# A change to a kernel

A Trainium2 kernel in raw Bass. Each change is traced through the code before it is run; then its result is given, and at the end why.

## The inputs

From the reference program:

~~~python
D_MODEL = 1024
BATCH = 1
SEQ = 2048
DEPTH = 2
DEC_BATCH = 8
DEC_SEQ = 1
PAST_LEN = 2048
PAGE_SIZE = 128
D_MIX = D_MODEL
A_HEADS = 8
A_KV_HEADS = 2
A_HEAD_DIM = 64
A_GROUP = A_HEADS // A_KV_HEADS
A_WIDTH = A_HEADS * A_HEAD_DIM
KV_WIDTH = A_KV_HEADS * A_HEAD_DIM
WINDOW = 128
BLOCK = 128
ROPE_THETA = 10000.0
B_WIDTH = D_MIX // 4
B_HEAD_DIM = 64
B_HEADS = B_WIDTH // B_HEAD_DIM
DECAY_LORA = 32
AAA_LORA = 32
B_SHIFT = 3 * B_WIDTH + DECAY_LORA + AAA_LORA
LNX_EPS = 1e-5 * 8 ** 2
C_WIDTH = D_MIX - A_WIDTH - B_WIDTH
C_BLOCKS = 4
C_BLOCK_DIM = C_WIDTH // C_BLOCKS
CONV_W = 4
LRU_C = 8.0
EPS = 1e-6
IN_SIZES = (A_WIDTH, KV_WIDTH, KV_WIDTH, A_WIDTH, B_SHIFT, B_WIDTH, C_WIDTH, C_WIDTH)
P_IN = sum(IN_SIZES)
IN_OFFSETS = tuple(int(o) for o in np.cumsum(IN_SIZES)[:-1])
B_OFFSETS = (B_WIDTH, 2 * B_WIDTH, 3 * B_WIDTH, 3 * B_WIDTH + DECAY_LORA)
kernel_name = "hymba_swa_rwkv7_rglru_step"
~~~

The reference program's inputs, by name, type and shape:

~~~text
x_prompt: float32 [1, 2048, 1024]
x_sample: float32 [8, 1, 1024]
c_prompt: float32 [1, 1024]
c_sample: float32 [8, 1024]
cache_swa_k: float32 [2, 8, 128, 2, 64]
cache_swa_v: float32 [2, 8, 128, 2, 64]
state_rwkv_shift: float32 [2, 8, 832]
state_rwkv_wkv: float32 [2, 8, 4, 64, 64]
state_lru_conv: float32 [2, 8, 3, 256]
state_lru_h: float32 [2, 8, 256]
norm_pre: float32 [2, 1024]
norm_post: float32 [2, 1024]
w_mod: float32 [2, 1024, 3072]
b_mod: float32 [2, 3072]
w_in: float32 [2, 1024, 2880]
w_out: float32 [2, 1024, 1024]
attn_sinks: float32 [2, 8]
rwkv_mu: float32 [2, 832]
rwkv_w0: float32 [2, 256]
rwkv_w_up: float32 [2, 32, 256]
rwkv_a0: float32 [2, 256]
rwkv_a_up: float32 [2, 32, 256]
rwkv_k_k: float32 [2, 256]
rwkv_k_a: float32 [2, 256]
rwkv_r_k: float32 [2, 4, 64]
rwkv_lnx_w: float32 [2, 256]
rwkv_lnx_b: float32 [2, 256]
lru_conv_w: float32 [2, 4, 256]
lru_conv_b: float32 [2, 256]
lru_gate_a_w: float32 [2, 4, 64, 64]
lru_gate_a_b: float32 [2, 256]
lru_gate_x_w: float32 [2, 4, 64, 64]
lru_gate_x_b: float32 [2, 256]
lru_lambda: float32 [2, 256]
~~~

## The kernel

This version passes the check below. Parts that the changes do not touch are left out, as marked.

~~~python
from contextlib import ExitStack
import numpy as np
import concourse.bass as bass
from concourse import mybir
ALU = mybir.AluOpType
ACT = mybir.ActivationFunctionType
F32 = mybir.dt.float32
BF16 = mybir.dt.bfloat16
AX_X = mybir.AxisListType.X
P = 128
D = 1024
KC = D // P
SEQ = 2048
NT = SEQ // P
# ... lines 15 to 35 left out
C_R, C_K, C_V, C_WA, C_KA, C_Q, C_XC, C_VA, C_GB, C_GC, C_GA = (
# ... lines 37 to 51 left out
def DONE(n):
    return n + 2
def BEFORE(n):
    return n + 1
# ... lines 56 to 60 left out
    def start(self, n):
        self.k, self.base = 0, n * self.per
# ... lines 63 to 68 left out
def over(ap, axis, count):
    v = ap.unsqueeze(axis)
    shape = list(v.shape)
# ... lines 72 to 78 stand in the diff
 gbc_mm gbc_out ga_mm ga_copied ga_out
 rope_ready qT_mm qT_ready kT_ready
 s0_mm s1_mm neg0 neg1 es0 es1 exp0 exp1 pT0_mm pT1_mm pT0_act pT0_dve pT1_act pT1_dve pv_mm yA_tm yAT_mm yA_ready window_moved
 y_mm y_sums y_root yn_ready ynT_mm yB_ready ytm_ready
# ... lines 83 to 89 stand in the diff
POOL_SEMS = "x_root y_root o_root".split()
DVE_SEMS = [k for k in TILE_SEMS + list(TILE_STEPS) if k not in PE_SEMS + ACT_SEMS + POOL_SEMS]
PE_STEPS = """ssq_mm proj_mm perm_mm lora_mm kk_mm lru_mm bonus_mm sa_mm vb_mm sr_mm s_mm mean_mm var_mm pt_mm pv_mm o_mm
 ossq_mm""".split()
ACT_STEPS = """root silu tw sig w kknorm gates lru_exps lru_root exp yroot oroot""".split()
DVE_STEPS = """sq ms h proj xs u kksq bonus_in skk vdiag bonus qrows s_new sr y neg ysq lru_t var pd h_new pt ys osq oms""".split()
SAMPLE_SEMS = ("pe", "act", "dve", "x_s", "in_small", "kv_in", "stored")
def AT(step, l):
    steps = next(x for x in (PE_STEPS, ACT_STEPS, DVE_STEPS) if step in x)
    return l * len(steps) + steps.index(step) + 1
DCHUNKS = [(128 * j, 128) for j in range(6)] + [(C_WA, 64), (C_KA, 128)] + [(C_Q + 128 * j, 128) for j in range(4)] + \
    [(C_XC, 128), (C_XC + 128, 128), (C_VA, 128), (C_GB, 128), (C_GB + 128, 128), (C_GC, 128), (C_GC + 128, 128)] + \
    [(C_GA + 128 * j, 128) for j in range(4)]
DGROUPS = ((C_R, 512, (0, 1, 2, 3)), (C_V, 448, (4, 5, 6, 7)), (C_Q, 512, (8, 9, 10, 11)), (C_XC, 384, (12, 13, 14)),
# ... lines 104 to 108 left out
DVE_X = 11
POOL_T = 3
DVE_T, DVE_L, DVE_D = 23, 14, 50
def program(nc, d):
    with ExitStack() as ctx:
        def sb(name, shape, dt=F32):
            return ctx.enter_context(nc.sbuf_tensor(name, shape, dt))
# ... lines 116 to 134 left out
        hT = sb("hT", [P, 2, KC, P])
        stA = sb("stA", [P, 512])
        stB = sb("stB", [P, 512])
        qk = sb("qk", [P, 640])
        rope = sb("rope", [P, 64])
        pB = sb("pB", [P, 7, P + 1])
# ... lines 141 to 159 left out
        Ub = sb("Ub", [P, PAIRS, HD])
# ... lines 161 to 166 stand in the diff
        flag = sb("flag", [P, 1])
        xsT = sb("xsT", [P, KC, B])
# ... lines 169 to 189 left out
        L = {k: sem("l_" + k) for k in (
            "const", "prm", "win", "wout", "wmod0", "wmod1", "wmod2", "wmod3", "wmod4", "wmod5", "mod_mm", "modT_mm", "row_mm", "row_out", "silu_c", "mod_out", "gpc", "gp_mm",
            "gp_out", "sp1", "sp2", "sp3", "cleared", "settled", "padded", "cast", "state", "x_in", "rope_in", "xr_in", "y_out",
            "dve_t", "dve_x", "pool_t", "pool_x", "pool_w", "act_t", "dve_l", "act_l", "zeros", "layer_end", "dve_d")}
# ... lines 194 to 247 left out
        rowbuf = [hT[:, 0, 4 * b:4 * b + 4, :].rearrange("p k t -> p (k t)") for b in range(2)]
        PS = {k: ctx.enter_context(nc.psum_tensor(k, [P, 512], F32))
              for k in ("G0", "G1", "M0", "M1", "M2", "M3", "M4", "M5")}
        G0, G1, M0, M1, M2, M3, M4, M5 = PS["G0"], PS["G1"], PS["M0"], PS["M1"], PS["M2"], PS["M3"], PS["M4"], PS["M5"]
# ... lines 252 to 254 left out
        def _(sp):
            sp.sem_inc(L["y_out"], 16)
            sp.sem_inc(L["state"], 16)
# ... lines 258 to 261 left out
            for l in range(DEPTH):
                src = d["x_prompt"] if l == 0 else d["x_mid"]
# ... lines 264 to 271 stand in the diff
                    sp.wait_ge(s["y_mm"], DONE(n))
                    sp.dma_start(xr, rows(src, i)).then_inc(L["xr_in"], 16)
# ... lines 274 to 289 stand in the diff
                    sp.dma_start(out[l], carry, allow_slow_non_contiguous=out is d["shift_p"]).then_inc(L["state"], 16)
# ... lines 291 to 319 left out
        def _(pe):
            for name in PE_SEMS:
                pe.sem_inc(s[name], TILE_STEPS.get(name, 1))
            mm = nc.tensor.matmul
            def T(out, in_, rows=P):
                return nc.tensor.transpose(out, in_, ident[0:rows, 0:rows])
            def fill(out, H, col, width, ks):
                for k in ks:
                    last = mm(out[:, 0:width], H[:, k, :], Win[:, k, col:col + width], start=k == 0, stop=k == KC - 1)
                return last
            def channels(out, H, col, width):
                for k in range(KC):
                    last = mm(out[0:width, :], Win[:, k, col:col + width], H[:, k, :], start=k == 0, stop=k == KC - 1)
                return last
# ... lines 334 to 338 left out
            with pe.Fori(0, DEPTH) as l:
# ... lines 340 to 359 left out
                for k in range(KC):
                    last = mm((M1 if k < 4 else M2)[:, P * (k % 4):P * (k % 4) + P],
# ... lines 362 to 365 left out
                def x_lo(m):
                    pe.wait_ge(s["xn_ready"], DONE(m))
                    for k in range(4):
                        last = T(G0[:, P * k:P * k + P], xa[:, P * k:P * k + P])
                    last.then_inc(s["xT_lo"], 1)
                def x_hi(m):
                    pe.wait_ge(s["hT_lo"], DONE(m))
                    for k in range(4, 8):
                        last = T(G0[:, P * (k - 4):P * (k - 4) + P], xa[:, P * k:P * k + P])
                    last.then_inc(s["xT_hi"], 1)
                def fill_rk(m, H):
                    pe.wait_ge(s["hT_hi"], DONE(m))
                    pe.wait_ge(s["gbc_out"], BEFORE(m))
# ... lines 379 to 390 stand in the diff
                    T(M1[:, 0:P], xs[:, 4, :])
                    T(M1[:, P:2 * P], xs[:, 5, :]).then_inc(s["vbT_mm"], 1)
                    pe.wait_ge(s["tw_ready"], DONE(m))
                    pe.wait_ge(s["pT1_act"], BEFORE(m))
                    for k in range(4):
                        last = mm(M0[:, P * k:P * k + P], lora[:, P * k:P * k + P], tw[:, :], start=True, stop=True)
                    last.then_inc(s["lora_mm"], 1)
# ... lines 398 to 406 stand in the diff
                    pe.wait_ge(s["rk_out"], DONE(n))
                    fill(G0, H, C_Q, 512, range(0, 6))
# ... lines 409 to 412 left out
                    fill(G0, H, C_Q, 512, range(6, KC)).then_inc(s["q_mm"], 1)
                    pe.wait_ge(s["bonus_in"], DONE(n))
                    pe.wait_ge(s["xv_out"], DONE(n))
                    mm(G1[:, 0:256], ones, bonv[:, :], start=True, stop=True).then_inc(s["bonus_mm"], 1)
                    pe.wait_ge(s["bd_ready"], DONE(n))
                    pe.wait_ge(s["a_ready"], DONE(n))
                    pe.wait_ge(s["vst_ready"], DONE(n))
                    pe.sem_inc(L["settled"], 1)
                    for w, (x, y) in enumerate(((bti, kap), (kap, bti))):
                        for u in range(U):
                            for r, m in zip(half, (M0, M1)):
# ... lines 424 to 427 left out
                    pe.wait_ge(s["o_ready"], BEFORE(n))
                    pe.sem_inc(L["settled"], 1)
# ... lines 430 to 437 left out
                    def squares(level):
                        pe.sem_inc(L["settled"], 1)
# ... lines 440 to 445 left out
                    def multiply(level):
# ... lines 447 to 450 left out
                        pe.sem_inc(L["settled"], 1)
# ... lines 452 to 461 left out
                    pe.sem_inc(L["settled"], 1)
# ... lines 463 to 472 left out
                    fill(G1, H, C_GA, 512, range(2, 4))
                    multiply(2)
                    squares(3)
                    fill(G1, H, C_GA, 512, range(4, 6))
                    pe.wait_ge(s["rope_ready"], DONE(n))
                    pe.wait_ge(s["bt_out"], DONE(n))
                    T(M3[:, 0:P], qk[:, 512:640])
                    for k in range(4):
                        last = T(M4[:, P * k:P * k + P], qk[:, P * k:P * k + P])
# ... lines 482 to 487 stand in the diff
                    def scores(j, ma, mb):
# ... lines 489 to 495 left out
# ... lines 496 to 506 stand in the diff
                                last = T(m[:, P * k:P * k + P], Pm[:, j, k, P * f:P * f + P])
                        return last
                    def values(j):
                        for k in range(4):
                            g = k % 2
                            for f in range(2):
                                last = mm(G1[:, HD * (4 * j + k):HD * (4 * j + k) + HD], PT[:, f, k, :],
                                          Vt[:, f, HD * g:HD * g + HD], start=f == 0, stop=f == 1)
                        return last
                    def right_side(m):
                        prev = S[:, m % 2]
                        pe.sem_inc(L["settled"], 1)
# ... lines 519 to 525 left out
                    def solve(m):
                        pe.wait_ge(s["rh_ready"], STEP(n, m + 1, 2))
                        pe.sem_inc(L["settled"], 1)
# ... lines 529 to 533 left out
                    def next_state(m):
                        prev = S[:, m % 2]
                        pe.wait_ge(s["u_act"], STEP(n, m + 1, 2))
                        pe.sem_inc(L["settled"], 1)
# ... lines 538 to 558 left out
                    def gates(j):
                        return channels(G0[:, P * j:P * j + P], H, C_GB + P * j, P)
                    pe.wait_ge(L["zeros"], l + 1)
# ... lines 562 to 569 stand in the diff
                        pe.wait_ge(s["hT_hi"], DONE(n + 1))
# ... lines 571 to 585 left out
                    probs(1, M0, M1).then_inc(s["pT1_mm"], 1)
# ... lines 587 to 590 left out
                    pe.wait_ge(s["pT1_act"], DONE(n))
                    pe.wait_ge(s["pT1_dve"], DONE(n))
                    values(1).then_inc(s["pv_mm"], 1)
                    if ahead:
                        fill_rk(n + 1, Hn)
                    pe.wait_ge(s["yA_tm"], DONE(n))
                    pe.wait_ge(s["yn_ready"], DONE(n))
                    for k in range(4):
                        last = T(M4[:, P * k:P * k + P], stA[:, P * k:P * k + P])
                    last.then_inc(s["yAT_mm"], 1)
                    for u in range(U):
# ... lines 602 to 608 stand in the diff
                    pe.wait_ge(s["yB_ready"], DONE(n))
                    def project(h, o):
                        for k in range(KC):
                            last = mm(o[:, :], yT[:, k, :], Wout[:, k, 512 * h:512 * h + 512], start=k == 0,
                                      stop=k == KC - 1)
                        return last
                    project(0, M5).then_inc(s["o0_mm"], 1)
                    if ahead:
                        front(n + 1)
                    project(1, M4).then_inc(s["o1_mm"], 1)
                x_lo(l * NT)
# ... lines 620 to 633 stand in the diff
                for k in range(KC):
                    last = mm(M0[:, 0:B], one, dsq[:, k, :], start=k == 0, stop=k == KC - 1)
                last.then_inc(smp["pe"], 1)
                pe.wait_ge(smp["dve"], AT("h", l))
                def proj_channels(g):
                    first, _, chunks = DGROUPS[g]
                    return to_channels(g, MODG + g, M1, B, [(DCHUNKS[j][0] - first, DCHUNKS[j][1], B * j) for j in chunks])
                for g, (col, width, _) in enumerate(DGROUPS):
                    column_groups((G0, G1)[g % 2][:, 0:width], dhp, lambda k: Win[:, k, col:col + width])\
# ... lines 643 to 649 left out
                for k in range(4):
                    last = mm(M0[:, B * k:B * k + B], lora[:, P * k:P * k + P], dtw[0:64, :], start=True, stop=True)
# ... lines 652 to 662 left out
                pe.wait_ge(smp["act"], AT("kknorm", l))
# ... lines 664 to 678 left out
                mm(M0[:, 0:16], ones, dyv[:, :], start=True, stop=True).then_inc(smp["pe"], 1)
                pe.wait_ge(smp["dve"], AT("ysq", l))
                mm(M0[:, 16:32], ones, dq1[:, :], start=True, stop=True).then_inc(smp["pe"], 1)
# ... lines 682 to 684 left out
                T(M5[:, 0:64], Pd[0:64, 0:P], 64).then_inc(smp["pe"], 1)
# ... lines 686 to 703 left out
        def _(act):
            for name in ACT_SEMS:
                act.sem_inc(s[name], TILE_STEPS.get(name, 1))
# ... lines 707 to 710 left out
            A(identb[:, :], ident, ACT.Copy).then_inc(L["cast"], 1)
            A(mkprev[:, :, :], RB[:, 0:256].rearrange("p (a b) -> p a b", a=2), ACT.Copy).then_inc(L["cast"], 1)
            A(mk[:, P:2 * P], RB[:, 256:384], ACT.Copy).then_inc(L["cast"], 1)
            with act.Fori(0, DEPTH) as l:
                act.wait_ge(s["o1_mm"], BEFORE(l * NT))
# ... lines 716 to 732 left out
                act.wait_ge(L["mod_out"], l + 1)
# ... lines 734 to 740 stand in the diff
                    for k in range(4):
                        last = A(H[:, k, :], G0[:, P * k:P * k + P], ACT.Identity, bias=mod[:, k, 0:1],
                                 scale=gs[:, k, 0:1])
                    last.then_inc(s["hT_lo"], 1)
                def copy_rk(m):
# ... lines 746 to 756 stand in the diff
                    A(tw[32:64, :], xs[32:64, 6, :], ACT.Copy).then_inc(s["tw_ready"], 1)
                def decays(m):
                    act.wait_ge(s["lora_mm"], DONE(m))
                    act.wait_ge(s["y_mm"], BEFORE(m))
                    act.wait_ge(s["ynT_mm"], BEFORE(m))
                    for p in range(PAIRS):
                        last = A(sgw[:, P * p:P * p + P], M0[:, P * p:P * p + P], ACT.Sigmoid, bias=par("w0")[:, p:p + 1])
                    last.then_inc(s["sgw_ready"], 1)
                    for p in range(PAIRS):
                        last = A(av[:, P * p:P * p + P], M0[:, 256 + P * p:256 + P * p + P], ACT.Sigmoid,
                                 bias=par("a0")[:, p:p + 1])
                    last.then_inc(s["a_ready"], 1)
                    act.wait_ge(s["kksum_mm"], DONE(m))
                    A(kkv, M2[:, 0:256], ACT.Sqrt).then_inc(s["kknorm"], 1)
                    act.wait_ge(s["cum_ready"], DONE(m))
# ... lines 772 to 778 stand in the diff
                    act.wait_ge(s["window_moved"], BEFORE(n))
                    A(Vt[:, 1, :], G1[:, 256:384], ACT.Copy).then_inc(s["xv_out"], 1)
# ... lines 781 to 786 left out
                    act.wait_ge(s["q_mm"], DONE(n))
                    A(qk[:, 0:512], G0[:, :], ACT.Copy).then_inc(s["q_out"], 1)
                    def power(level):
# ... lines 790 to 795 left out
                        A(NW[half[0], w:], M0[half[0], 256 * w:512].rearrange("p (w u c) -> p w u c", u=U, c=CH),
                          ACT.Copy).then_inc(s["inv_act"], 1)
                    power(1)
                    act.wait_ge(s["btT_mm"], DONE(n))
                    for r, m in zip(half, (M3, M4)):
                        last = A(bkT[r], m[r, :].rearrange("p (w u c) -> p w u c", w=2, c=HD), ACT.Copy)
# ... lines 802 to 813 left out
                    A(kT[:, P:2 * P], M3[:, 0:P], ACT.Copy).then_inc(s["kT_ready"], 1)
                    A(qT[:, :, :], M4[:, :].rearrange("p (c t) -> p c t", c=4), ACT.Copy).then_inc(s["qT_ready"], 1)
                    act.wait_ge(s["lru_t"], DONE(n))
# ... lines 817 to 823 stand in the diff
                    def exps(j, ma, mb, neg, es, done):
# ... lines 825 to 832 left out
                    def solved(m):
                        act.wait_ge(s["u_mm"], STEP(n, m + 1, 2))
                        for r, o in zip(half, HB):
# ... lines 836 to 843 stand in the diff
                    exps(1, M0, M1, s["neg1"], s["es1"], s["exp1"])
                    solved(1)
                    act.wait_ge(s["pT1_mm"], DONE(n))
                    A(PT[:, 0, :, :], M0[:, :].rearrange("p (k q) -> p k q", k=4), ACT.Copy).then_inc(s["pT1_act"], 1)
                    act.wait_ge(s["ga_copied"], DONE(n))
                    A(stB[:, :], stB[:, :], ACT.Silu).then_inc(s["ga_out"], 1)
# ... lines 850 to 861 stand in the diff
                    if ahead:
                        decays(n + 1)
                    act.wait_ge(s["o1_mm"], DONE(n))
# ... lines 865 to 877 stand in the diff
                A(dsg[:, :, :], pj[:, 15:23, :], ACT.Silu).then_inc(smp["act"], 1)
                act.wait_ge(smp["dve"], AT("xs", l))
                A(dtw[0:32, :], dx[0:32, 6, :], ACT.Tanh)
                A(dtw[32:64, :], dx[32:64, 6, :], ACT.Copy).then_inc(smp["act"], 1)
                act.wait_ge(smp["pe"], AT("lora_mm", l))
                for p in range(PAIRS):
                    A(dw[:, p, :], M0[:, B * p:B * p + B], ACT.Sigmoid, bias=par("w0")[:, p:p + 1])
                    last = A(da[:, p, :], M0[:, 16 + B * p:16 + B * p + B], ACT.Sigmoid, bias=par("a0")[:, p:p + 1])
# ... lines 886 to 911 left out
        def _(pool):
            for name in POOL_SEMS:
                pool.sem_inc(s[name], 1)
# ... lines 915 to 920 left out
            with pool.Fori(0, DEPTH) as l:
                def x_root(m):
                    xlink.start(m)
                    pool.wait_ge(s["x_squared"], DONE(m))
                    pool.sem_inc(L["pool_w"], 1)
# ... lines 926 to 939 stand in the diff
                    link(ts(small[:, 5:6], small[:, 5:6], D * EPS, None, ALU.add))
# ... lines 941 to 948 stand in the diff
            for name in DVE_SEMS:
                dve.sem_inc(s[name], TILE_STEPS.get(name, 1))
# ... lines 951 to 958 left out
            ms(pB[:, :, :], 0.0)
# ... lines 960 to 963 left out
            front = Link(dve, L["dve_x"], DVE_X)
            ll = Link(dve, L["dve_l"], DVE_L)
            dl = Link(dve, L["dve_d"], DVE_D)
            dve.sem_inc(L["layer_end"], 1)
            with dve.Fori(0, DEPTH) as l:
# ... lines 969 to 983 left out
                for g in range(MODG):
                    dve.wait_ge(L["mod_mm"], l * 24 + 4 * (g + 1))
                    cp(rowbuf[g % 2], (G0, G1)[g % 2][:, :]).then_inc(L["row_out"], 1)
# ... lines 987 to 1013 left out
# ... lines 1014 to 1020 stand in the diff
                    dve.wait_ge(s["xT_hi"], DONE(m))
                    for k in range(4, 8):
                        last = ts(H[:, k, :], G0[:, P * (k - 4):P * (k - 4) + P], gs[:, k, 0:1], mod[:, k, 0:1],
                                  ALU.mult, ALU.add)
                    last.then_inc(s["hT_hi"], 1)
                xsk = xs[:, 2:4, :].rearrange("p c t -> p (c t)")
                xsr = xs[:, 0:2, :].rearrange("p c t -> p (c t)")
                xsv = xs[:, 4:6, :].rearrange("p c t -> p (c t)")
# ... lines 1029 to 1034 stand in the diff
                    front(tt(xs[0:64, 6, :], pB[0:64, 6, 0:P], pB[0:64, 6, 1:P + 1], ALU.subtract))
                    front(tt(xs[:, :, :], xs[:, :, :], over(par("mu"), 2, P), ALU.mult))
                    tt(xs[:, 0:6, :], xs[:, 0:6, :], pB[:, 0:6, 1:P + 1], ALU.add)
                    tt(xs[0:64, 6, :], xs[0:64, 6, :], pB[0:64, 6, 1:P + 1], ALU.add).then_inc(s["xs_ready"], 1)
                    dve.wait_ge(s["xs_ready"], DONE(m))
                    cp(pB[:, :, 0:1], pB[:, :, P:P + 1]).then_inc(s["carried"], 1)
                    dve.wait_ge(s["y_mm"], BEFORE(m))
                    front(tt(v3(kkr), xs[:, 2:4, :], over(par("kk"), 2, P), ALU.mult))
                    tt(tmp, kkr, kkr, ALU.mult).then_inc(s["sq_ready"], 1)
                def operands(m):
                    dve.wait_ge(s["sgw_ready"], DONE(m))
                    front(nc.vector.tensor_tensor_scan(cum, con("reset"), sgw, 0.0, ALU.mult, ALU.add))
                    tt(cx, cum, sgw, ALU.subtract).then_inc(s["cum_ready"], 1)
                    dve.wait_ge(s["a_ready"], DONE(m))
                    front(stt(v3(kmod), v3(av), -1.0, over(par("ka"), 2, P), ALU.add, ALU.mult))
                    front(stt(kmod, kmod, 1.0, xsk, ALU.add, ALU.mult))
                    dve.wait_ge(s["kknorm"], DONE(m))
                    front(ts(kkv, kkv, 1e-12, None, ALU.max))
                    front(rcp(kkv, kkv))
                    front(tt(kkv, kkr, kkv, ALU.mult))
                    front(tt(av, av, kkv, ALU.mult))
                    front(tt(v3(bonv[:, :]), xs[:, 0:2, :], over(par("rk"), 2, P), ALU.mult))
# ... lines 1057 to 1059 left out
                    tt(bti, v4(av), v4(Em), ALU.mult)
# ... lines 1061 to 1067 stand in the diff
                    mv = M1[:, 0:256].rearrange("p (a h v) -> p a h v", a=PAIRS, h=2)
# ... lines 1069 to 1071 left out
                    last.then_inc(s["vst_ready"], 1)
                    dve.wait_ge(s["xv_out"], DONE(n))
# ... lines 1074 to 1084 left out
                    tt(bonv[:, :], G1[:, 0:256], xsv, ALU.mult).then_inc(s["bonus_out"], 1)
                    dve.wait_ge(s["gA_mm"], DONE(n))
                    o = CST["mst"][0]
                    later = cst[:, o:o + 512]
# ... lines 1089 to 1094 left out
                    dve.wait_ge(s["o_ready"], BEFORE(n))
# ... lines 1096 to 1100 left out
                    def power_T(level):
                        dve.wait_ge(s["inv_mm"], STEP(n, level, 5))
                        if level == 1:
                            dve.wait_ge(s["q_init"], DONE(n))
                        if level > 1:
                            dve.wait_ge(s["q_mm5"], STEP(n, level - 1, 5))
                        w = 0 if level < 5 else 1
                        cp(NW[half[1], w:], M1[half[1], 256 * w:512].rearrange("p (w u c) -> p w u c", u=U, c=CH))\
                            .then_inc(s["inv_dve"], 1)
                    def product(level):
                        dve.wait_ge(s["q_mm5"], STEP(n, level, 5))
                        for r, m in zip(half, HB):
                            last = tt(Q[r, :, :], Q[r, :, :], m[r, 256:512].rearrange("p (u c) -> p u c", c=CH), ALU.add)
                        last.then_inc(s["q_dve"], 1)
                    power_T(1)
                    dve.wait_ge(s["gC_mm"], DONE(n))
                    for r, m in zip(half, HB):
# ... lines 1118 to 1125 stand in the diff
                    tt(r4[:, :, 0, :], q4[:, :, 1, :], over(rope[:, 32:64], 1, 10), ALU.mult)
                    link(tt(r4[:, :, 1, :], q4[:, :, 0, :], over(rope[:, 32:64], 1, 10), ALU.mult))
                    link(tt(qk[:, :].rearrange("p (h f) -> p h f", f=HALF),
# ... lines 1129 to 1136 stand in the diff
                    stt(lth, la2, 1.0, lth, ALU.add, ALU.mult).then_inc(s["lru_t"], 1)
                    product(3)
                    power_T(4)
                    dve.wait_ge(s["lru_root"], DONE(n))
# ... lines 1141 to 1144 left out
                    product(4)
# ... lines 1146 to 1150 left out
                    power_T(5)
                    def maxima(j, ma, mb, ready, neg):
# ... lines 1153 to 1158 left out
                        link(stt(m4, m4, SCALE, sk, ALU.mult, ALU.max))
# ... lines 1160 to 1168 stand in the diff
                            last = ts(RH[r, :, :], o[r, 0:P].rearrange("p (a b) -> p a b", a=2), -1.0, None, ALU.mult)
                        last.then_inc(s["rh_ready"], 1)
                    def state(m, ready, value):
                        dve.wait_ge(ready, value)
                        pend = Ep[:, :].rearrange("p (a t) -> p a t", a=2)[:, :, CH * m + CH - 1:CH * m + CH]
                        for r, o in zip(half, HB):
# ... lines 1175 to 1182 stand in the diff
                    cp(PT[:, 1, :, :], M4[:, :].rearrange("p (k q) -> p k q", k=4)).then_inc(s["pT0_dve"], 1)
# ... lines 1184 to 1186 left out
                    cp(PT[:, 1, :, :], M1[:, :].rearrange("p (k q) -> p k q", k=4)).then_inc(s["pT1_dve"], 1)
# ... lines 1188 to 1205 left out
                    dve.wait_ge(s["pv_mm"], DONE(n))
                    link(tt(stA[:, :].rearrange("p (k v) -> p k v", v=HD), G1[:, :].rearrange("p (k v) -> p k v", v=HD),
# ... lines 1208 to 1211 left out
                    cp(Vt[:, 0, :], Vt[:, 1, :])
# ... lines 1213 to 1218 stand in the diff
                        last = cp(yb[HD * h:HD * h + HD, :].rearrange("p (u t) -> p u t", t=CH),
# ... lines 1220 to 1228 left out
                    if ahead:
# ... lines 1230 to 1237 left out
                x_mean(l * NT)
# ... lines 1239 to 1249 stand in the diff
                    ins.then_inc(smp["dve"], 1)
                    dve.wait_ge(smp["dve"], AT(step, l))
# ... lines 1252 to 1255 left out
                signal(ts(dr1[:, :], M0[:, 0:B], 1.0 / D, EPS, ALU.mult, ALU.add), "ms")
                dve.wait_ge(smp["act"], AT("root", l))
                dl(rcp(dr2[:, :], dr2[:, :]))
                dl(tt(dh[:, :, :], xsT[:, :, :], over(dr2[:, :], 1, KC), ALU.mult))
                dl(tt(dh[:, :, :], dh[:, :, :], gs[:, :, 1:1 + B], ALU.mult))
                signal(tt(dh[:, :, :], dh[:, :, :], mod[:, 0:8, 1:1 + B], ALU.add), "h")
                for g, (_, width, _) in enumerate(DGROUPS):
                    dve.wait_ge(L["row_mm"], l * (ROWS - MODG) + (g + 1))
                    cp(rowbuf[g % 2][:, 0:width], (G0, G1)[g % 2][:, 0:width]).then_inc(L["row_out"], 1)
# ... lines 1265 to 1289 left out
                dve.wait_ge(smp["act"], AT("kknorm", l))
# ... lines 1291 to 1345 left out
                dve.wait_ge(smp["act"], AT("lru_root", l))
# ... lines 1347 to 1364 left out
                dve.wait_ge(smp["pe"], AT("pv_mm", l))
# ... lines 1366 to 1370 left out
                for h in range(2):
                    dve.wait_ge(L["row_mm"], l * (ROWS - MODG) + (len(DGROUPS) + h + 1))
                    cp(rowbuf[h], (G0, G1)[h][:, :]).then_inc(L["row_out"], 1)
# ... lines 1374 to 1386 left out
def _lay_out(inp):
    f = np.float32
    g = {k: np.ascontiguousarray(np.asarray(v)) for k, v in inp.items()}
    def channels(x, n):
        return x.reshape(DEPTH, n, P).transpose(0, 2, 1)
# ... lines 1392 to 1490 left out
~~~

## The check

Each version is built for the chip and then run in the instruction-level simulator with its race detector on. The run must end, and the outputs must be finite and agree with the reference within bounds. A version can fail by a data race, a semaphore race, a deadlock, NaN or inf, wrong values, a read of memory that it has not written, or a refusal by the build. The simulator fills memory that was never written with NaN and refuses most reads of bytes that still belong to an earlier tile. The race detector takes semaphore waits and drains, with what follows from them, as order. Queue order serves between TensorE's matmuls and transposes, except in the row-tile case below; on another engine it does not order a compute instruction's write after an earlier compute instruction's read, whatever the distance. It also counts as data races, when nothing orders them, two engines on one PSUM bank and 32-partition quadrant, reads included; two matmuls from different row tiles of one tiling mode into one bank and quadrant; and two Pool instructions in which different Q7 cores both read or both write the same 16 partitions, the cores being counted from each operand's start partition. A wait on an engine's compute instruction covers its earlier compute instructions. Most reads of SBUF or PSUM bytes last written under another tensor's name are refused, padding included.

## Change 1, to the kernel above

~~~diff
--- before.py
+++ after.py
@@ -72,7 +72,7 @@
     shape[axis] = count
     return v.to_broadcast(shape)
 TILE_SEMS = """x_squared x_root xn_ready xT_lo xT_hi hT_lo hT_hi
- rk_mm vwk_mm rk_out vwk_out pB_ready q_mm q_out xs_ready carried tw_ready lora_mm vbT_mm vst_ready
+ rk_mm wka_mm wka_out waT_mm v_mm rk_out pB_ready q_mm q_out xs_ready carried tw_ready lora_mm vbT_mm vst_ready
  sq_ready kksum_mm sgw_ready a_ready cum_ready exps_ready bonus_in bd_ready bonus_mm bonus_out
  gA_mm gB_mm gC_mm ntn_ready q_init g_ready gC_ready btT_mm bt_out
  xv_mm xv_out conv_ready lru_mm gates_ready lru_exps lru_t lru_root yC_ready kknorm
@@ -83,7 +83,7 @@
  s_mm o0_mm o1_mm o_squared o_root o_ready""".split()
 TILE_STEPS = {"inv_mm": 5, "inv_act": 5, "inv_dve": 5, "q_mm5": 5, "q_dve": 5, "rh_ready": 2, "rh_mm": 2, "u_mm": 2,
               "u_act": 2, "s_ready": 2}
-ACT_SEMS = """kknorm lru_root hT_lo x_squared rk_out vwk_out pB_ready q_out xv_out tw_ready sgw_ready a_ready
+ACT_SEMS = """kknorm lru_root hT_lo x_squared rk_out wka_out pB_ready q_out xv_out tw_ready sgw_ready a_ready
  exps_ready gbc_out inv_act bt_out gates_ready lru_exps qT_ready kT_ready ga_copied ga_out es0 es1 exp0 exp1
  u_act pT0_act pT1_act yA_ready o_squared""".split()
 PE_SEMS = [k for k in TILE_SEMS + list(TILE_STEPS) if k.endswith("_mm") or k in ("xT_lo", "xT_hi", "q_mm5")]
@@ -161,6 +161,7 @@
         S = sb("S", [P, 2, PAIRS, HD])
         bonv = sb("bonv", [P, 256])
         lh = sb("lh", [P, 2, P])
+        wab = sb("wab", [P, 64])
         expo = sb("expo", [P, 1])
         xcb = sb("xcb", [P, 2, P + 3])
         hcar = sb("hcar", [P, 2])
@@ -264,8 +265,9 @@
                 dst = d["y_prompt"] if l == DEPTH - 1 else d["x_mid"]
                 def rows(x, i):
                     return x[bass.ds(i * P, P), :]
-                def load(i, n):
+                def load_x(i):
                     sp.dma_start(xa[:, :], rows(src, i)).then_inc(L["x_in"], 16)
+                def load_rope(i, n):
                     sp.wait_ge(s["rope_ready"], BEFORE(n))
                     sp.dma_start(rope[:, :], d["rope"][i]).then_inc(L["rope_in"], 16)
                 def residual_and_store(i, n):
@@ -274,16 +276,22 @@
                     sp.wait_ge(s["o_ready"], DONE(n))
                     sp.dma_start(rows(dst, i), ob).then_inc(L["y_out"], 16)
                 sp.wait_ge(L["layer_end"], l + 1)
-                load(0, l * NT)
+                load_x(0)
+                load_rope(0, l * NT)
                 if l == 0:
                     sp.wait_ge(L["mod_mm"], 24 - NWM + 1)
                     sp.dma_start(Win[:, :, :], d["w_in"][0]).then_inc(L["win"], 16)
                     sp.dma_start(Wout[:, :, :], d["w_out"][0]).then_inc(L["wout"], 16)
-                with sp.Fori(0, NT - 1) as i:
+                sp.wait_ge(s["xT_hi"], DONE(l * NT))
+                load_x(1)
+                with sp.Fori(0, NT - 2) as i:
                     n = l * NT + i
-                    sp.wait_ge(s["xT_hi"], DONE(n))
-                    load(i + 1, n + 1)
+                    sp.wait_ge(s["xT_hi"], DONE(n + 1))
+                    load_x(i + 2)
+                    load_rope(i + 1, n + 1)
                     residual_and_store(i, n)
+                load_rope(NT - 1, l * NT + NT - 1)
+                residual_and_store(NT - 2, l * NT + NT - 2)
                 residual_and_store(NT - 1, l * NT + NT - 1)
                 for out, carry in ((d["k_p"], kT[:, 0:P]), (d["v_p"], Vt[:, 0, :]), (d["shift_p"], pB[:, :, 0]),
                                    (d["wkv_p"], S[:, 0, :, :]), (d["conv_p"], xcb[:, :, 0:3]), (d["h_p"], hcar[:, :])):
@@ -379,12 +387,17 @@
                     for j in range(4):
                         last = channels(G0[:, P * j:P * j + P], H, C_R + P * j, P)
                     last.then_inc(s["rk_mm"], 1)
-                def fill_vwk(m, H):
+                def fill_wka(m, H):
+                    pe.wait_ge(s["pT1_act"], BEFORE(m))
+                    fill(M0, H, C_WA, 192, range(KC)).then_inc(s["wka_mm"], 1)
+                def fill_v(m, H):
                     pe.wait_ge(s["yA_tm"], BEFORE(m))
-                    for j in range(2):
-                        channels(G1[:, P * j:P * j + P], H, C_V + P * j, P)
-                    channels(G1[:, 2 * P:3 * P], H, C_WA, 64)
-                    fill(G1[:, 3 * P:4 * P], H, C_KA, P, range(KC)).then_inc(s["vwk_mm"], 1)
+                    channels(G1[:, 0:P], H, C_V, P)
+                    pe.wait_ge(s["wka_out"], DONE(m))
+                    pe.wait_ge(s["pT1_dve"], BEFORE(m))
+                    pe.sem_inc(L["settled"], 1)
+                    T(M1[0:64, 256:256 + P], wab[:, :]).then_inc(s["waT_mm"], 1)
+                    channels(G1[:, P:2 * P], H, C_V + P, P).then_inc(s["v_mm"], 1)
                 def front(m):
                     pe.wait_ge(s["xs_ready"], DONE(m))
                     pe.wait_ge(s["pT1_dve"], BEFORE(m))
@@ -398,9 +411,9 @@
                     pe.wait_ge(s["sq_ready"], DONE(m))
                     pe.wait_ge(s["ytm_ready"], BEFORE(m))
                     mm(M2[:, 0:256], ones, tmp, start=True, stop=True).then_inc(s["kksum_mm"], 1)
-                def tile(n, b, ahead):
+                def tile(n, b, ahead, next2):
                     H, Hn = hT[:, b], hT[:, 1 - b]
-                    pe.wait_ge(s["vwk_out"], DONE(n))
+                    pe.wait_ge(s["pB_ready"], DONE(n))
                     for j in range(2):
                         channels(G1[:, P * j:P * j + P], H, C_XC + P * j, P)
                     fill(G1[:, 2 * P:3 * P], H, C_VA, P, range(KC)).then_inc(s["xv_mm"], 1)
@@ -482,6 +495,9 @@
                     last.then_inc(s["qT_mm"], 1)
                     multiply(3)
                     squares(4)
+                    if ahead:
+                        pe.wait_ge(s["q_out"], DONE(n))
+                        x_lo(n + 1)
                     fill(G1, H, C_GA, 512, range(6, 8)).then_inc(s["ga_mm"], 1)
                     multiply(4)
                     squares(5)
@@ -496,11 +512,10 @@
                         return last
                     pe.wait_ge(s["qT_ready"], DONE(n))
                     pe.wait_ge(s["kT_ready"], DONE(n))
+                    if ahead:
+                        x_hi(n + 1)
                     scores(0, M3, M4).then_inc(s["s0_mm"], 1)
                     multiply(5)
-                    if ahead:
-                        pe.wait_ge(s["q_out"], DONE(n))
-                        x_lo(n + 1)
                     def probs(j, ma, mb):
                         for f, m in ((0, ma), (1, mb)):
                             for k in range(4):
@@ -562,8 +577,6 @@
                     pe.wait_ge(s["inv_act"], STEP(n, 5, 5))
                     pe.wait_ge(s["inv_dve"], STEP(n, 5, 5))
                     scores(1, M0, M1).then_inc(s["s1_mm"], 1)
-                    if ahead:
-                        x_hi(n + 1)
                     pe.wait_ge(s["q_dve"], STEP(n, 5, 5))
                     right_side(0)
                     if ahead:
@@ -602,7 +615,8 @@
                         last = T(M3[0:HD, P * u:P * u + P], ytm[:, u, :])
                     last.then_inc(s["ynT_mm"], 1)
                     if ahead:
-                        fill_vwk(n + 1, Hn)
+                        fill_wka(n + 1, Hn)
+                        fill_v(n + 1, Hn)
                     pe.wait_ge(s["yC_ready"], DONE(n))
                     pe.wait_ge(s["s_ready"], STEP(n, 2, 2))
                     pe.wait_ge(s["yA_ready"], DONE(n))
@@ -620,14 +634,15 @@
                 x_hi(l * NT)
                 pe.wait_ge(L["win"], (l + 1) * 16)
                 fill_rk(l * NT, hT[:, 0])
-                fill_vwk(l * NT, hT[:, 0])
+                fill_wka(l * NT, hT[:, 0])
+                fill_v(l * NT, hT[:, 0])
                 pe.wait_ge(L["wout"], (l + 1) * 16)
                 front(l * NT)
                 with pe.Fori(0, NT // 2 - 1) as i:
-                    tile(l * NT + 2 * i, 0, True)
-                    tile(l * NT + 2 * i + 1, 1, True)
-                tile(l * NT + NT - 2, 0, True)
-                tile(l * NT + NT - 1, 1, False)
+                    tile(l * NT + 2 * i, 0, True, True)
+                    tile(l * NT + 2 * i + 1, 1, True, True)
+                tile(l * NT + NT - 2, 0, True, False)
+                tile(l * NT + NT - 1, 1, False, False)
                 one = con("reset")[:, 1:2].to_broadcast([P, P])
                 pe.wait_ge(s["o1_mm"], BEFORE((l + 1) * NT))
                 pe.wait_ge(smp["dve"], AT("sq", l))
@@ -734,7 +749,6 @@
                 act.wait_ge(L["zeros"], l + 1)
                 def x_square(m):
                     act.wait_ge(L["x_in"], (m + 1) * 16)
-                    act.wait_ge(s["rope_ready"], BEFORE(m))
                     A(RB[:, :], xa[:, :], ACT.Square, accum_out=small[:, 0:1]).then_inc(s["x_squared"], 1)
                 def h_lo(m, H):
                     act.wait_ge(s["xT_lo"], DONE(m))
@@ -746,11 +760,15 @@
                     act.wait_ge(s["rk_mm"], DONE(m))
                     act.wait_ge(s["carried"], BEFORE(m))
                     A(pB[:, 0:4, 1:P + 1], G0[:, :].rearrange("p (c t) -> p c t", c=4), ACT.Copy).then_inc(s["rk_out"], 1)
-                def copy_vwk(m):
-                    act.wait_ge(s["vwk_mm"], DONE(m))
-                    A(pB[:, 4:6, 1:P + 1], G1[:, 0:256].rearrange("p (c t) -> p c t", c=2), ACT.Copy)
-                    A(pB[0:64, 6, 1:P + 1], G1[0:64, 256:384], ACT.Copy).then_inc(s["pB_ready"], 1)
-                    A(qk[:, 512:640], G1[:, 384:512], ACT.Copy).then_inc(s["vwk_out"], 1)
+                def copy_wka(m):
+                    act.wait_ge(s["wka_mm"], DONE(m))
+                    A(qk[:, 512:640], M0[:, 64:192], ACT.Copy)
+                    A(wab[:, :], M0[:, 0:64], ACT.Copy).then_inc(s["wka_out"], 1)
+                def copy_v(m):
+                    act.wait_ge(s["waT_mm"], DONE(m))
+                    A(pB[0:64, 6, 1:P + 1], M1[0:64, 256:256 + P], ACT.Copy)
+                    act.wait_ge(s["v_mm"], DONE(m))
+                    A(pB[:, 4:6, 1:P + 1], G1[:, 0:256].rearrange("p (c t) -> p c t", c=2), ACT.Copy).then_inc(s["pB_ready"], 1)
                 def low_rank(m):
                     act.wait_ge(s["xs_ready"], DONE(m))
                     A(tw[0:32, :], xs[0:32, 6, :], ACT.Tanh)
@@ -772,7 +790,7 @@
                     A(Em, cum, ACT.Exp, scale=DECAY)
                     A(Ep[:, :], cum, ACT.Exp, scale=-DECAY)
                     A(Ex, cx, ACT.Exp, scale=-DECAY).then_inc(s["exps_ready"], 1)
-                def tile(n, b, ahead):
+                def tile(n, b, ahead, next2):
                     act.wait_ge(s["xv_mm"], DONE(n))
                     act.wait_ge(s["conv_ready"], BEFORE(n))
                     A(xcb[:, :, 3:P + 3], G1[:, 0:256].rearrange("p (c t) -> p c t", c=2), ACT.Copy)
@@ -817,7 +835,7 @@
                     A(lth, lth, ACT.Sqrt).then_inc(s["lru_root"], 1)
                     power(4)
                     if ahead:
-                        x_square(n + 1)
+                        h_lo(n + 1, hT[:, 1 - b])
                     act.wait_ge(s["ga_mm"], DONE(n))
                     A(stB[:, :], G1[:, :], ACT.Copy).then_inc(s["ga_copied"], 1)
                     power(5)
@@ -836,8 +854,6 @@
                             last = A(Ub[r], o[r, 0:P].rearrange("p (a b) -> p a b", a=2), ACT.Copy)
                         last.then_inc(s["u_act"], 1)
                     exps(0, M3, M4, s["neg0"], s["es0"], s["exp0"])
-                    if ahead:
-                        h_lo(n + 1, hT[:, 1 - b])
                     solved(0)
                     act.wait_ge(s["pT0_mm"], DONE(n))
                     A(PT[:, 0, :, :], M3[:, :].rearrange("p (k q) -> p k q", k=4), ACT.Copy).then_inc(s["pT0_act"], 1)
@@ -850,12 +866,16 @@
                     act.wait_ge(s["gbc_mm"], DONE(n))
                     act.wait_ge(s["o1_mm"], BEFORE(n))
                     A(yT[:, 4:8, :], G0[:, :].rearrange("p (c t) -> p c t", c=4), ACT.Silu).then_inc(s["gbc_out"], 1)
+                    if next2:
+                        act.wait_ge(s["pv_mm"], DONE(n))
+                        x_square(n + 2)
                     if ahead:
                         copy_rk(n + 1)
                     act.wait_ge(s["yAT_mm"], DONE(n))
                     A(yT[:, 0:4, :], M4[:, :].rearrange("p (c t) -> p c t", c=4), ACT.Copy).then_inc(s["yA_ready"], 1)
                     if ahead:
-                        copy_vwk(n + 1)
+                        copy_wka(n + 1)
+                        copy_v(n + 1)
                         low_rank(n + 1)
                     act.wait_ge(s["o0_mm"], DONE(n))
                     A(RB[:, 0:512], M5[:, :], ACT.Square, accum_out=small[:, 3:4])
@@ -865,13 +885,14 @@
                     A(RB[:, 512:1024], M4[:, :], ACT.Square, accum_out=small[:, 4:5]).then_inc(s["o_squared"], 1)
                 x_square(l * NT)
                 h_lo(l * NT, hT[:, 0])
-                for step in (copy_rk, copy_vwk, low_rank, decays):
+                for step in (copy_rk, copy_wka, copy_v, low_rank, decays):
                     step(l * NT)
+                x_square(l * NT + 1)
                 with act.Fori(0, NT // 2 - 1) as i:
-                    tile(l * NT + 2 * i, 0, True)
-                    tile(l * NT + 2 * i + 1, 1, True)
-                tile(l * NT + NT - 2, 0, True)
-                tile(l * NT + NT - 1, 1, False)
+                    tile(l * NT + 2 * i, 0, True, True)
+                    tile(l * NT + 2 * i + 1, 1, True, True)
+                tile(l * NT + NT - 2, 0, True, False)
+                tile(l * NT + NT - 1, 1, False, False)
                 act.wait_ge(smp["dve"], AT("ms", l))
                 A(dr2[:, :], dr1[:, :], ACT.Sqrt).then_inc(smp["act"], 1)
                 act.wait_ge(smp["dve"], AT("proj", l))
@@ -926,14 +947,14 @@
                     xlink(ts(small[:, 1:2], small[:, 0:1], D * EPS, None, ALU.add))
                     tt(small[:, 7:8], small[:, 1:2], minus, ALU.pow).then_inc(s["x_root"], 1)
                     xlink.end()
-                def tile(n, ahead):
+                def tile(n, next2):
                     link.start(n)
-                    if ahead:
-                        x_root(n + 1)
                     pool.wait_ge(s["y_sums"], DONE(n))
                     pool.sem_inc(L["pool_w"], 1)
                     link(ts(small[:, 56:60], small[:, 52:56], HD * LNX_EPS, None, ALU.add))
                     tt(small[:, 56:60], small[:, 56:60], minus.to_broadcast([P, 4]), ALU.pow).then_inc(s["y_root"], 1)
+                    if next2:
+                        x_root(n + 2)
                     pool.wait_ge(s["o_squared"], DONE(n))
                     link(tt(small[:, 5:6], small[:, 3:4], small[:, 4:5], ALU.add))
                     pool.sem_inc(L["pool_w"], 1)
@@ -941,8 +962,10 @@
                     tt(small[:, 60:61], small[:, 5:6], minus, ALU.pow).then_inc(s["o_root"], 1)
                     link.end()
                 x_root(l * NT)
-                with pool.Fori(0, NT - 1) as i:
+                x_root(l * NT + 1)
+                with pool.Fori(0, NT - 2) as i:
                     tile(l * NT + i, True)
+                tile(l * NT + NT - 2, False)
                 tile(l * NT + NT - 1, False)
         @block.vector
         def _(dve):
@@ -1014,7 +1037,6 @@
                 dve.wait_ge(L["sp3"], 2 * l + 2)
                 ll.end()
                 def x_mean(m):
-                    front.start(m)
                     dve.wait_ge(s["x_root"], DONE(m))
                     ts(xa[:, :], xa[:, :], small[:, 7:8], ROOT_D, ALU.mult, ALU.mult).then_inc(s["xn_ready"], 1)
                 def h_hi(m, H):
@@ -1029,6 +1051,7 @@
                 v3 = lambda t: t.rearrange("p (c t) -> p c t", c=2)
                 v4 = lambda t: t.rearrange("p (u c) -> p u c", c=CH)
                 def token_shift(m):
+                    front.start(m)
                     dve.wait_ge(s["pB_ready"], DONE(m))
                     dve.wait_ge(s["bonus_out"], BEFORE(m))
                     tt(xs[:, 0:6, :], pB[:, 0:6, 0:P], pB[:, 0:6, 1:P + 1], ALU.subtract)
@@ -1061,7 +1084,7 @@
                     tt(kti, v4(kmod), v4(Em), ALU.mult)
                     tt(rti, v4(xsr), v4(Ep[:, :]), ALU.mult).then_inc(s["bd_ready"], 1)
                     front.end()
-                def tile(n, b, ahead):
+                def tile(n, b, ahead, next2):
                     link.start(n)
                     dve.wait_ge(s["vbT_mm"], DONE(n))
                     vv = Vst[:, :, :].rearrange("p (a m) v -> p a m v", m=NCH)
@@ -1118,8 +1141,10 @@
                         last = tt(G3T[r], m[r, 0:256].rearrange("p (u c) -> p u c", c=CH), over(con("mit")[r, r], 1, U),
                                   ALU.mult)
                     last.then_inc(s["gC_ready"], 1)
+                    product(1)
+                    power_T(2)
                     dve.wait_ge(s["q_out"], DONE(n))
-                    dve.wait_ge(s["vwk_out"], DONE(n))
+                    dve.wait_ge(s["wka_out"], DONE(n))
                     dve.wait_ge(L["rope_in"], (n + 1) * 16)
                     q4 = qk[:, :].rearrange("p (h a f) -> p h a f", a=2, f=HALF)
                     r4 = rot.rearrange("p (h a f) -> p h a f", a=2, f=HALF)
@@ -1129,8 +1154,6 @@
                             qk[:, :].rearrange("p (h f) -> p h f", f=HALF), over(rope[:, 0:32], 1, 20), ALU.mult))
                     tt(q4[:, :, 0, :], q4[:, :, 0, :], r4[:, :, 0, :], ALU.subtract)
                     tt(q4[:, :, 1, :], q4[:, :, 1, :], r4[:, :, 1, :], ALU.add).then_inc(s["rope_ready"], 1)
-                    product(1)
-                    power_T(2)
                     product(2)
                     power_T(3)
                     dve.wait_ge(s["lru_exps"], DONE(n))
@@ -1160,9 +1183,9 @@
                         ts(small[:, 16 + 4 * j:20 + 4 * j], m4, -1.0, None, ALU.mult)
                         tt(small[:, 32 + 4 * j:36 + 4 * j], sk, m4, ALU.subtract).then_inc(neg, 1)
                     if ahead:
-                        x_mean(n + 1)
+                        h_hi(n + 1, hT[:, 1 - b])
+                    product(5)
                     maxima(0, M3, M4, s["s0_mm"], s["neg0"])
-                    product(5)
                     def rhs(m):
                         dve.wait_ge(s["rh_mm"], STEP(n, m + 1, 2))
                         for r, o in zip(half, HB):
@@ -1175,8 +1198,6 @@
                             last = tt(S[r, (m + 1) % 2, :, :], o[r, P:2 * P].rearrange("p (a b) -> p a b", a=2),
                                       pend[r].to_broadcast([HD, 2, HD]), ALU.mult)
                         last.then_inc(s["s_ready"], 1)
-                    if ahead:
-                        h_hi(n + 1, hT[:, 1 - b])
                     rhs(0)
                     maxima(1, M0, M1, s["s1_mm"], s["neg1"])
                     dve.wait_ge(s["pT0_mm"], DONE(n))
@@ -1213,6 +1234,8 @@
                     cp(mk[:, 0:P], mkprev[:, 1, :]).then_inc(s["window_moved"], 1)
                     dve.wait_ge(s["gbc_out"], DONE(n))
                     tt(yT[:, 6:8, :], yT[:, 6:8, :], lh[:, :, :], ALU.mult).then_inc(s["yC_ready"], 1)
+                    if next2:
+                        x_mean(n + 2)
                     dve.wait_ge(s["ynT_mm"], DONE(n))
                     yb = Ep
                     for h in range(2):
@@ -1239,11 +1262,12 @@
                 h_hi(l * NT, hT[:, 0])
                 token_shift(l * NT)
                 operands(l * NT)
+                x_mean(l * NT + 1)
                 with dve.Fori(0, NT // 2 - 1) as i:
-                    tile(l * NT + 2 * i, 0, True)
-                    tile(l * NT + 2 * i + 1, 1, True)
-                tile(l * NT + NT - 2, 0, True)
-                tile(l * NT + NT - 1, 1, False)
+                    tile(l * NT + 2 * i, 0, True, True)
+                    tile(l * NT + 2 * i + 1, 1, True, True)
+                tile(l * NT + NT - 2, 0, True, False)
+                tile(l * NT + NT - 1, 1, False, False)
                 dve.wait_ge(s["o_ready"], BEFORE((l + 1) * NT))
                 dl.start(l)
                 def signal(ins, step):
~~~

### Trace

1. The diff, hunk by hunk.
- Semaphores: `vwk_mm`, `vwk_out` go; `wka_mm`, `waT_mm`, `v_mm` (PE, by the `_mm` suffix) and `wka_out` (ACT) come.
- New SBUF `wab` [128, 64] fp32, 256 B a partition.
- SP: `load` splits; x loads run two tiles ahead, rope one.
- PE: `fill_wka` writes `M0[:, 0:192]`; `fill_v` writes `G1[:, 0:256]` and transposes `wab` into `M1[0:64, 256:384]`; `tile` waits `pB_ready`; `x_lo`, `x_hi` (G0) move earlier.
- ACT: `x_square` loses the `rope_ready` wait and moves to `x_square(n + 2)` behind `pv_mm`; `copy_wka`, `copy_v` new; `h_lo` earlier; prologue `x_square(l * NT + 1)` (RB, `small[:, 0:1]`).
- Pool: `x_root(n + 2)` after `y_root`; prologue `x_root(l * NT + 1)`.
- DVE: `front.start` moves to `token_shift`; `product(1)`, `power_T(2)` before rope; `h_hi` earlier, `product(5)` before `maxima`; `x_mean(n + 2)` after `yC_ready`; prologue `x_mean(l * NT + 1)`.

2. Counts. `DONE(n) = n + 2`, `BEFORE(n) = n + 1`, each tile semaphore outside `TILE_STEPS` preset to 1. x loads per layer: 1 + 1 + 14 = 16, so `x_in` reaches (m+1)·16 at load m. Rope loads: 1 + 14 + 1 = 16. Stores: 14 + 2 = 16. `x_square`, `x_root`, `x_mean`: two in the prologue plus tiles 0..13, 16 each. The PE loop runs 7 trips, tiles 0..13, then 14 and 15. `front.start(m)` and `front.end()` still bracket the same linked instructions, since `x_mean` holds none. All counts agree.

3. `xa`, one buffer. `load_x(i + 2)` waits `xT_hi` DONE(n+1). That follows `x_lo(n+1)`'s wait on `xn_ready`, which follows `x_root` and `x_squared`, so every reader of tile n+1 is finished. For n = 0: `xT_hi` ≥ 3, then load 2. Load m+1 is issued only after tile m was consumed, so two loads never share `x_in` in flight.

4. Can the new waits form a cycle? SP in trip n: `xT_hi`(n+1), load x(n+2), `rope_ready` DONE(n), load rope(n+1), `y_mm`(n), `o_ready`(n). PE's `x_hi(n+1)` lies mid tile n and needs `x_mean(n+1)` from DVE tile n−1 or the prologue. ACT's `x_square(n+2)` needs `pv_mm`(n) and the load, both independent of later ACT work. Pool reaches `x_root(n+2)` after `y_sums`(n); DVE's `x_mean(n+2)` waits on it, just before the `ynT_mm` wait. `ynT_mm` follows PE's wait on `yn_ready`, which needs `y_root` and so `y_sums`; the DVE lines that raise these two are left out. PE `fill_v` waits `wka_out`; ACT `copy_wka` sits after the `yAT_mm` wait and PE issues `wka_mm` after `yAT_mm`. `product(5)` waits `q_mm5` step 5, which PE issues after `x_hi` and `scores(0)`; DVE's `h_hi` comes first. The printed lines give no cycle.

5. G0. `x_lo(n+1)` waits `q_out` DONE(n), the last read of G0; `x_hi` waits `hT_lo`. `gates` follows the `hT_hi` DONE(n+1) wait. `H` = `hT[:, 1 - b]` was last read by PE in tile n−1, covered by the wait on `xT_lo`, a later PE instruction.

6. M0. `fill_wka(m)` waits `pT1_act` BEFORE(m), ACT's last read of M0 in tile m−1; DVE's `maxima(1)` precedes it through `neg1`, `exps(1)`. `front(m)`'s lora matmuls overwrite M0 after `fill_v`'s wait on `wka_out` DONE(m), which covers both copies. `C_WA + 64 = C_KA` follows from the group `(C_V, 448, (4, 5, 6, 7))`: 128 + 128 + 64 + 128 = 448. So `M0[:, 0:64]` is WA, token-major, and `M0[:, 64:192]` is KA. The `fill` into M0 starts with `start=k == 0` in a bank no other group uses then.

7. M1. The transpose waits `pT1_dve` BEFORE(m) and `wka_out`; ACT's read in `exps(1)` precedes `pT1_act`. Input [128, 64], identity 128×128, output [64, 128] fp32: legal, and `wab` is written by `copy_wka` first. ACT reads it after `waT_mm`. `front`'s `T(M1[:, 0:P], ...)` waits `xs_ready`, which follows `pB_ready`, so ACT has left the bank. The next write of `wab` waits `wka_mm`(m+1), later than the transpose on PE.

8. G1, `pB`, `qk`. `pB_ready` now sits on the last G1 copy, so `tile`'s wait frees G1. `copy_v` follows `copy_rk`'s wait on `carried` BEFORE(m). `qk[:, 512:640]` was read by `T(M3[:, 0:P], ...)` in tile m−1, earlier on PE than `wka_mm`. DVE waits `wka_out` before rope.

9. `small[:, 0:1]` and `small[:, 7:8]`. `x_square(m)` waits `x_in`, which by step 3 follows Pool's read for m−1 and DVE's `x_mean(m−1)`. Both slots are free, for m = 1 in the prologue as well.

10. RB in the steady state. `x_square` writes all of `RB`. The removed `rope_ready` wait shows that `rot` lives in RB, and the new `pv_mm` wait points to `PT`, read by `values`; the alias lines are left out. `pv_mm` DONE(n) follows PE's `rope_ready` wait and sits on `values(1)`, covering both. The later `A(RB[:, 0:512], M5...)` is a write after a write on ACT, behind `o0_mm`. Is it ordered? DVE's `x_mean(n+2)` waits `x_root`, hence `x_squared`; DVE's later `yB_ready` (the `yb` copies follow) is waited on by PE before `project(0)`. That chain orders it. In the old code the same two writers were separated by many waits.

11. RB in the prologue. `x_square(l*NT + 1)` runs after `decays`, with only the `x_in` wait. That wait follows `xT_hi`(l·NT), hence `x_squared`(l·NT), so the two squares are ordered. DVE's `x_mean(l*NT + 1)` waits for it before tile 0 writes `rot`. Does anything else in RB stay live here? `operands` writes `bti`, `kti`, `rti`, `kmod`, `cx` and `decays` writes `Em`, `Ex`, `sgw`, all read in tile 0. In the old code `x_square(n+1)` ran after `power(4)`, before which `btT_mm` was waited on, and the `o` squares write both RB halves between `low_rank` and the end of the tile, with `A(RB[:, 512:1024], ...)` after `decays(n+1)` and `RB[:, 0:512]` before. A front buffer in the upper half would already be destroyed. One in the lower half, written by `decays` or `operands`, would survive in the old code and be hit now; whether one exists is in the omitted lines. `mkprev` and `mk` are copied out of RB once, before the layer loop.

12. Pool neighbours. `x_root` keeps its `pool_w` increment and `xlink`; `xlink.start(m)` runs for m in order 0..15 per layer. It touches columns 0, 1, 7 while `link` touches 3..5, 52..60, over the same partitions, separated from the `y_root` instruction as before by waits on `x_squared` and `o_squared`; all operands start at partition 0, so cores coincide.

13. Weighing. No printed line gives a fault: counts match, banks M0, M1, G0, G1 are handed over by waits, and no cycle appears. Open points lie in omitted lines: RB's aliases for the prologue square, and the DVE position of `y_sums`. The riskiest new access is the whole-RB write of `x_square(n + 2)`, closed by `act.wait_ge(s["pv_mm"], DONE(n))`. The forecast is a pass, with a race on RB as the next likeliest outcome.

Verdict before the run: it passes the check (chance of passing: 66 in 100).

### Result

The version passed the check. It also gave the right result on a Trainium2 chip.

## Why change 1 passed

A near version deadlocked:

~~~text
DeadlockException: Deadlock detected!
simulate(): machine quiescent with 45 timeline(s) still parked — deadlock:
  core 0 I-109: parked on SemWait { wait: SyncWait { sync_type: semaphore, id: 191, ant_name: Some("s_o_ready"), wait_mode: sem_ge_imm, wait_value: Some(16), wait_reg: None }, receive_overhead_ns: 0 }
  core 0 I-2353: parked on SemWait { wait: SyncWait { sync_type: semaphore, id: 184, ant_name: Some("s_yB_ready"), wait_mode: sem_ge_reg, wait_value: None, wait_reg: Some("PE_tmp_1811") }, receive_overhead_ns: 29 }
[cut]
~~~

From that version to this one (the hunks that bear on the fault; 5 others are left out):

~~~diff
--- before.py
+++ after.py
@@ -1085,5 +1085,5 @@
                     tt(rti, v4(xsr), v4(Ep[:, :]), ALU.mult).then_inc(s["bd_ready"], 1)
                     front.end()
-                def tile(n, b, ahead, later):
+                def tile(n, b, ahead, next2):
                     link.start(n)
                     dve.wait_ge(s["vbT_mm"], DONE(n))
@@ -1235,5 +1235,5 @@
                     dve.wait_ge(s["gbc_out"], DONE(n))
                     tt(yT[:, 6:8, :], yT[:, 6:8, :], lh[:, :, :], ALU.mult).then_inc(s["yC_ready"], 1)
-                    if later:
+                    if next2:
                         x_mean(n + 2)
                     dve.wait_ge(s["ynT_mm"], DONE(n))
~~~

The delicate place is the end of the two-tile lookahead. `x_mean(m)` waits `s["x_root"]` at `DONE(m)` = m + 2. In layer 0 Pool raises `x_root` 16 times (two in the prologue, 14 loop trips) on a preset of 1, so it stops at 17. VectorE may therefore call `x_mean(n + 2)` only for n up to 13. The guard is `if next2:`, False for tiles 14 and 15.

The near version named that parameter `later`. VectorE's `tile` also holds `later = cst[:, o:o + 512]`, which rebinds the name before `if later:`. The message fits that access pattern testing true: tile 14 emits `x_mean(16)`, which waits for 18. That increment needs layer 1's `load_x(0)`, which SP issues only after tile 14's `o_ready` wait.

SP's `residual_and_store(NT - 2, ...)` waits `DONE(14)` = 16, the value on which I-109 is parked for `s_o_ready`. I-2353 waits on `s_yB_ready` through a PE register, likely for tile 14, as VectorE stands before its `ynT_mm` wait. VectorE's own entry is cut from the message.

The rule comes from the code: a wait must not need an increment of the next layer that is itself held behind that wait. The `later = cst[...]` line stands in the passing kernel too, harmless because no parameter shares its name.

The trace in hindsight. One step has a false detail that did not affect the result: step 12 says `x_root` is separated from the `y_root` instruction "as before" by waits on `x_squared` and `o_squared`, but in the new order only the `x_squared` wait stands between them, and the `o_squared` wait comes after `x_root(n + 2)`. Step 11's "all read in tile 0" is not shown for `sgw`, `cx`, `kmod`, `Em` and `Ex`, whose reads for tile 0 lie in the prologue's `operands` and `decays`. Step 2 decided it: "two in the prologue plus tiles 0..13, 16 each" recounts as 2 + 14. It took `next2` to keep its passed value and never looked for a rebinding in VectorE's `tile`, the place where the near version broke.

Steps 4, 5, 10 and 11 rested on left-out lines: the raisers of `y_sums` and `yn_ready`, the `gates` call, `yB_ready`, and RB's aliases. That `rot` and `PT` live in RB was a guess from the waits. The pass settles both open doubts of step 13: the prologue `x_square(l * NT + 1)` destroys nothing live in RB, and `y_sums` closes no cycle. It does not confirm the aliases.

To carry over. When a change adds a flag parameter that guards lookahead work in each engine's function, search each body for an assignment to that name. Then count, for the last tiles, the value each guarded wait needs against the increments the producer makes in that layer.
